# A change to a kernel

A Trainium2 kernel in raw Bass. Each change is traced through the code before it is run; then its result is given, and at the end why.

## The inputs

From the reference program:

~~~python
D_MODEL = 1024
BATCH = 1
SEQ = 128
DEPTH = 2
DEC_BATCH = 1
DEC_SEQ = 256
PAST_LEN = 128
GRID_W = 64
EPS = 1e-6
N_MOD = 6
POOL_GROUPS = 4
POOL_WINDOWS = (2, 4, 8, 16)
POOL_DIM = D_MODEL // 2
POOL_GROUP_DIM = POOL_DIM // POOL_GROUPS
ATT_HEADS = 4
ATT_QK_DIM = 64
ATT_V_DIM = 2 * ATT_QK_DIM
ATT_QK_TOTAL = ATT_HEADS * 2 * ATT_QK_DIM
ATT_DIM = ATT_HEADS * ATT_V_DIM
ROPE_BASE = 10000.0
Q_BLOCK = 128
SSD_DIM = D_MODEL // 2
SSD_HEAD_DIM = 64
SSD_HEADS = SSD_DIM // SSD_HEAD_DIM
SSD_GROUPS = 2
SSD_STATE = 128
SSD_CONV_W = 3
SSD_CHUNK = 128
SSD_XBC_DIM = SSD_DIM + 2 * SSD_GROUPS * SSD_STATE
MIX_DIM = POOL_DIM + ATT_DIM + SSD_DIM
IN_SIZES = (POOL_DIM, ATT_QK_TOTAL, ATT_QK_TOTAL, ATT_DIM, SSD_DIM, SSD_XBC_DIM, 2 * SSD_HEADS)
IN_DIM = sum(IN_SIZES)
FFN_DIM = ((8 * D_MODEL // 3 + 127) // 128) * 128
FFN_CONV_W = 3
kernel_name = 'hybrid_flow_prefix_trunk'
~~~

The reference program's inputs, by name, type and shape:

~~~text
x_prompt: float32 [1, 128, 1024]
x_sample: float32 [1, 256, 1024]
c: float32 [1, 1024]
cache_attn_k: float32 [1, 2, 128, 4, 2, 64]
cache_attn_v: float32 [1, 2, 128, 4, 128]
state_ssd: float32 [1, 2, 2, 8, 64, 128]
c_ctx: float32 [1024]
w_mod: float32 [2, 1024, 6144]
b_mod: float32 [2, 6144]
norm1_g: float32 [2, 1024]
w_in: float32 [2, 1024, 3600]
pool_w: float32 [2, 4, 128, 128]
pool_scale: float32 [2, 512]
att_lambda: float32 [2, 4, 64]
att_subln_g: float32 [2, 128]
ssd_conv_w: float32 [2, 3, 1024]
ssd_conv_b: float32 [2, 1024]
ssd_dt_bias: float32 [2, 2, 8]
ssd_A_log: float32 [2, 2, 8]
ssd_D: float32 [2, 8]
ssd_norm_g: float32 [2, 512]
w_gate: float32 [2, 1024, 3072]
b_gate: float32 [2, 3072]
w_branch: float32 [2, 1536, 1024]
w_out: float32 [2, 1024, 1024]
norm2_g: float32 [2, 1024]
ffn_w_up: float32 [2, 1024, 5632]
ffn_conv_w: float32 [2, 3, 5632]
ffn_conv_b: float32 [2, 5632]
ffn_w_down: float32 [2, 2816, 1024]
final_norm_g: float32 [1024]
~~~

## The kernel

This version passes the check below. Parts that the changes do not touch are left out, as marked.

~~~python
from contextlib import ExitStack
import numpy as np
import concourse.bass as bass
from concourse import mybir
F32 = mybir.dt.float32
F32R = mybir.dt.float32r
ALU = mybir.AluOpType
ACT = mybir.ActivationFunctionType
AX = mybir.AxisListType
P = 128
D = 1024
KT = D // P
DEPTH = 2
SEQ, LAT, PAST = 128, 256, 128
GRID_W = 64
EPS = 1e-6
# ... lines 17 to 22 stand in the diff
QK = 64
SCALE = QK ** -0.5
SSD_H, SSD_P, SSD_G = 8, 64, 2
# ... lines 26 to 30 left out
FT = FFN // P
NEG = -1e30
TINY = 1e-37
XBC, UU, QQ, KK, VV, ZZ, GATE, BRANCH, OUT, UP, DOWN = (
    "xbc", "u", "q", "k", "v", "z", "gate", "branch", "out", "up", "down")
GROUPS = ([(XBC, j) for j in range(8)] + [(UU, j) for j in range(4)] + [(QQ, j) for j in range(4)]
          + [(KK, j) for j in range(4)] + [(VV, c) for c in range(NCH)] + [(ZZ, j) for j in range(4)]
          + [(GATE, j) for j in range(24)] + [(BRANCH, j) for j in range(24)]
          + [(OUT, j) for j in range(8)] + [(UP, j) for j in range(2 * FT)] + [(DOWN, j) for j in range(8)])
NG = len(GROUPS)
G_OF = {g: i for i, g in enumerate(GROUPS)}
BANKS = 4
# ... lines 43 to 45 left out
UNITS = ([(XBC, j, 0) for j in range(8)] + [(UU, j, 0) for j in range(4)] + [(QQ, j, 0) for j in range(4)]
# ... lines 47 to 49 left out
         + [(DOWN, j, c) for j in range(8) for c in range(3)])
NU = len(UNITS)
U_OF = {u: i for i, u in enumerate(UNITS)}
# ... lines 53 to 55 left out
POOLED_SQ = KT - 2
MODT = 6 * KT
MOD_HEAD = 2 * KT
MOD_G2 = 5 * KT
UP0 = U_OF[(UP, 0, 0)]
# ... lines 61 to 68 left out
for _u in range(DEPTH * NU):
# ... lines 70 to 78 left out
def joint_place(u):
    return next((u - u0 for u0 in (0, UP0) if u0 <= u < u0 + JOINT), None)
def updates(u):
    kind, _j, part = UNITS[u]
    return kind == OUT or kind == DOWN and part == 2
def closing_unit(g):
    kind, j = GROUPS[g]
    return U_OF[{VV: (VV, 0, 3), BRANCH: (BRANCH, j - j % 2, 0), DOWN: (DOWN, j, 2)}.get(kind, (kind, j, 0))]
def lo_number(n):
    return LO_NUMBER[n]
def done_after(u):
    kind, j, part = UNITS[u]
# ... lines 91 to 94 left out
    if kind == DOWN:
        return [G_OF[(DOWN, j)]] if part == 2 else []
    return [G_OF[(kind, j)]]
def mod_places():
    tiles = [(l, m) for l in range(DEPTH) for m in range(MODT)][MOD_HEAD:]
# ... lines 100 to 106 stand in the diff
MOD_PLACES = mod_places()
G2_LAST = [max(u for (_l, u), t in MOD_PLACES.items() if t == (lw, MODT - 1)) for lw in range(DEPTH)]
def mod_after(l, u):
    return MOD_PLACES.get((l, u))
MODS = [(l, u) for l in range(DEPTH) for u in range(NU) if mod_after(l, u)]
MOD_NO = {lu: i for i, lu in enumerate(MODS)}
MOD_LEAD = 4
def stream_order():
    order = []
    for n in range(DEPTH * NU + MOD_LEAD):
        if n < DEPTH * NU:
# ... lines 118 to 125 left out
for _u, (_k, _j, _c) in enumerate(UNITS):
    COLS[_u] = P * (DOWN_CUTS[_c][1] - DOWN_CUTS[_c][0]) if _k == DOWN else P * KT
# ... lines 128 to 135 left out
NBIAS = DEPTH * (MODT + KT)
TAB = {}
_at = 0
for _name, _n in (("ident", P), ("eps", 1), ("sel", 16), ("ones", P), ("le", P), ("ge", P), ("gt", P), ("lt", P),
# ... lines 140 to 146 left out
NMISC = 15
NCONV = 8 + 2 * FT
M_DT, M_DTT, M_SM, M_PW, M_ATT, M_SSD, M_N2 = 1, 2, 3, 4, 8, 12, 14
S_TASKS = ((0, 0), (1, 1), (2, 0), (2, 1))
ROTATE_SLOTS = (0, 1, 2, 3, 5, 6)
SLOT_PW, SLOT_X, SLOT_A, SLOT_S, SLOT_Y = 4, 14, 15, 17, 19
SLOT_BD = {4: (0, 1), 7: (2, 3)}
SLOT_WDC = 7
# ... lines 155 to 160 stand in the diff
    return y_ if rest == 0 and 0 <= y_ < NY else None
def norm_number(l, nth):
    return 2 * l + nth - 1
def count(l, per, i):
    return l * per + i + 1
class Steps:
    def __init__(self, eng, sem):
        self.eng, self.sem, self.n = eng, sem, 0
    def then(self, ins):
        ins.then_inc(self.sem, 1)
        self.n += 1
        self.eng.wait_ge(self.sem, self.n)
def tables():
# ... lines 174 to 179 left out
    put("ones", 1.0)
# ... lines 181 to 213 left out
def build(nc, wstream, whead, par, bias, tab, xs, xp, cvec, cvec_rows, kc, vc, st0, fng, y, newk, newv, news):
    ctx = ExitStack()
    with ctx:
        def sb(name, shape, dt=F32, where=ctx):
            return where.enter_context(nc.sbuf_tensor(name, shape, dt))
        def sem(name):
            return ctx.enter_context(nc.semaphore(name))
# ... lines 221 to 227 left out
        with ExitStack() as a:
            gates = sb("gates", [P, 24, T], where=a)
# ... lines 230 to 237 left out
        with ExitStack() as a:
            ah = sb("ah", [P, FT, T], F32R, where=a)
            al = sb("al", [P, FT, T], F32R, where=a)
        with ExitStack() as a:
            junk_front = sb("junk_front", [P, 2, D], where=a)
        with ExitStack() as a:
# ... lines 244 to 246 left out
        with ExitStack() as a:
            head = sb("head", [P, MOD_HEAD, P * KT], where=a)
        sb("main_region", [P, 24 * T + 8 * T + 4 * T + 4 * UW + HEADS * T])
        with ExitStack() as a:
# ... lines 251 to 255 left out
        with ExitStack() as a:
# ... lines 257 to 260 left out
            with ExitStack() as b:
# ... lines 262 to 264 left out
        with ExitStack() as a:
            junk_ffn = sb("junk_ffn", [P, 2, D], where=a)
            sq0 = sb("sq0", [P, KT, T], where=a)
# ... lines 268 to 273 stand in the diff
        sb("mixer_region", [P, 2 * KT * T + 2 * D])
        with ExitStack() as a:
            ada = sb("ada", [P, NCH, 2, 32], where=a)
# ... lines 277 to 279 left out
        th = sb("th", [P, 2, T])
        with ExitStack() as a:
            bd = sb("bd", [P, 4, P], F32R, where=a)
        sqa = sb("sqa", [P, T])
        rs = sb("rs", [P, T])
# ... lines 285 to 287 left out
        mod = sb("mod", [P, MODT, 2])
        macc = sb("macc", [P, MODT, 2])
# ... lines 290 to 308 left out
        with ExitStack() as a:
# ... lines 310 to 314 left out
        fg = sb("fg", [P, KT])
# ... lines 316 to 320 left out
        misc = ctx.enter_context(nc.psum_tensor("misc", [P, 512], F32))
        mix5 = ctx.enter_context(nc.psum_tensor("mix5", [P, 512], F32))
        mix6 = ctx.enter_context(nc.psum_tensor("mix6", [P, 512], F32))
        mix7 = ctx.enter_context(nc.psum_tensor("mix7", [P, 512], F32))
        dtc = gates[:, 13, :]
# ... lines 326 to 331 stand in the diff
            return prm[:, at:at + n]
        wdt = prm_("wdt", 0, KT * 16).rearrange("p (k c) -> p k c", k=KT)
        def tab_(name):
            at, n = TAB[name]
            return tb[:, at:at + n]
        ident, ones, le, ge, gt, lt = (tab_(n) for n in ("ident", "ones", "le", "ge", "gt", "lt"))
# ... lines 338 to 350 left out
        fg_in = sem("fg_in")
# ... lines 352 to 361 left out
        mod_used = sem("mod_used")
# ... lines 363 to 369 left out
        misc_done = sem("misc_done")
        att_ss = sem("att_ss")
        z_ss = sem("z_ss")
        zeroed = sem("zeroed")
        sq_done = sem("sq_done")
        sq_sum = sem("sq_sum")
# ... lines 376 to 381 stand in the diff
        x_new = sem("x_new")
        cv_init = sem("cv_init")
        cv_done = sem("cv_done")
# ... lines 385 to 436 left out
        gb_done = sem("gb_done")
        mg_done = sem("mg_done")
# ... lines 439 to 445 stand in the diff
        pool_step = sem("pool_step")
        SP_N1, SP_OP, SP_OT, SP_Z, SP_MG, SP_N2, SP_FF = 0, 8, 12, 16, 20, 28, 36
        NSPLIT = SP_FF + FT
        F_N1, F_MG, F_N2, F_FF = 0, 8, 16, 24
        NFULL = F_FF + FT
# ... lines 451 to 459 left out
        def group_read(eng, l, g):
            kind, j = GROUPS[g]
            s_, per, i = {XBC: (cv_done, NCONV, j), UP: (cv_done, NCONV, 8 + j), UU: (u_in, 4, j), QQ: (qk_in, 8, j),
                          KK: (qk_in, 8, HEADS + j), VV: (v_in, NCH, j), ZZ: (z_done, 4, j), GATE: (g_done, 24, j),
                          BRANCH: (gb_done, 24, j), OUT: (x_new, 16, j), DOWN: (x_new, 16, KT + j)}[kind]
            eng.wait_ge(s_, count(l, per, i))
        def misc_read(eng, l, i):
            if i == 0 or i == M_N2:
                eng.wait_ge(rs_ready, count(l, 2, i == M_N2))
            elif i == M_DT:
                eng.wait_ge(dt_in, l + 1)
            elif i == M_DTT:
                eng.wait_ge(dt_raw, l + 1)
            elif i == M_SM:
                eng.wait_ge(sm_done, l + 1)
            elif i < M_ATT:
                eng.wait_ge(op_done, count(l, 4, i - M_PW))
            elif i < M_SSD:
# ... lines 478 to 482 left out
        def _(sp):
            sp.dma_start(cs[:, :], cvec).then_inc(cs_in, 16)
            sp.dma_start(bm[:, :], bias).then_inc(cs_in, 16)
            sp.dma_start(tb[:, 0:TAB_FIRST], tab[:, 0:TAB_FIRST]).then_inc(ones_in, 16)
            def load_head(j):
                sp.dma_start(head[:, 2 * j:2 * j + 2, :], whead[j].rearrange("p (a c) -> p a c", a=2)) \
                    .then_inc(head_in[j], 16)
            load_head(0)
            sp.dma_start(x[:, :, 0:LAT], xs).then_inc(x_in, 16)
            sp.dma_start(x[:, :, CTX0:T], xp).then_inc(x_in, 16)
            for j in range(1, KT // 2):
                load_head(j)
            for i, (l, kind, u) in enumerate(STREAM):
                if i == JOINT:
                    for j in range(KT // 2, KT):
                        load_head(j)
                    sp.dma_start(tb[:, TAB_FIRST:NTAB], tab[:, TAB_FIRST:NTAB]).then_inc(tab_in, 16)
                if kind == "w":
                    if l or u >= NRAW:
                        wait_lo(sp, l * NU + u - NRAW)
                    sp.dma_start(raw[:, raw_slot(u), 0:COLS[u]], wstream[i, :, 0:COLS[u]]) \
                        .then_inc(raw_in[raw_slot(u)], 16)
                else:
                    n = MOD_NO[l, u]
# ... lines 507 to 512 stand in the diff
            nc.gpsimd.memset(cv[:, :, :], 0.0).then_inc(zeroed, 1)
            nc.gpsimd.memset(cpad[:, :, :], 0.0).then_inc(zeroed, 1)
            def sum_square(j, n):
                if j >= POOLED_SQ:
                    return
                pool.wait_ge(sq_done, KT + (KT - 1) * n + j + 1)
                if j == 0:
                    nc.gpsimd.tensor_copy(sqa[:, :], th[:, 0, :]).then_inc(sq_sum, 1)
                else:
                    pool.wait_ge(sq_sum, POOLED_SQ * n + j)
                    nc.gpsimd.tensor_tensor(sqa[:, :], sqa[:, :], th[:, j % 2, :], ALU.add).then_inc(sq_sum, 1)
# ... lines 524 to 541 left out
            def pooling(l, j):
                tmp = [gates[:, 20:22, :].rearrange("p a t -> p (a t)")[:, 0:UW],
# ... lines 544 to 557 left out
                for (a, b), u0 in zip(SEGS, (ULAT, UCTX)):
# ... lines 559 to 563 left out
                    ins = nc.gpsimd.tensor_tensor(out[:, a:b], out[:, a:b], ut[:, j, u0:u0 + n], ALU.subtract)
# ... lines 565 to 570 left out
            pool.dma_start(fg[:, :], fng).then_inc(fg_in, 16)
            for l in range(DEPTH):
                if l:
                    pool.wait_ge(mod_used, sum(lu[0] < l for lu in MODS))
# ... lines 575 to 577 left out
                for u in range(NU):
                    if u == OUT0:
                        pool.wait_ge(mod_used, sum(lu < (l, UP0) for lu in MODS))
# ... lines 581 to 604 left out
                    if BRANCH0 + 5 <= u < BRANCH0 + 9:
                        for j in (2 * (u - BRANCH0 - 5), 2 * (u - BRANCH0 - 5) + 1):
                            pool.wait_ge(gb_done, count(l, 24, KT + j))
                            nc.gpsimd.tensor_tensor(gates[:, j, :], gates[:, j, :], gates[:, KT + j, :], ALU.add) \
# ... lines 609 to 613 left out
                    if OUT0 <= u < UP0:
                        if u == OUT0:
                            pool.wait_ge(misc_done, count(l, NMISC, 0))
                        sum_square(u - OUT0, norm_number(l, 1))
                    if u == DOWN0 + 2 and l + 1 < DEPTH:
                        pool.wait_ge(h_full, count(l, NFULL, NFULL - 1))
                        load_params(l + 1)
                    if u >= DOWN0 and UNITS[u][2] == 2:
# ... lines 622 to 631 stand in the diff
        @block.tensor
        def _(pe):
            mm = nc.tensor.matmul
            def mean_squares(l, i):
# ... lines 636 to 646 stand in the diff
                        last = mm(acc[2 * v + k // 4][:, P * (k % 4):P * (k % 4) + P],
                                  cpad[:, k, v:v + 1].to_broadcast([P, P]), ident, start=True, stop=True)
                    last.then_inc(rows_made, 1)
            def shift_pair(p):
# ... lines 651 to 654 left out
                for k in range(KT):
                    g = k % 4
                    last = mm(mix6[32 * g:32 * g + 32, 0:2 * P], cpad[:, k, :], head[:, 4 * p:4 * p + 3:2, P * k:P * k + P],
                              start=(k < 4), stop=(k >= 4))
                last.then_inc(part_done, 1)
            def shift_sums(p):
# ... lines 661 to 663 left out
                for i in range(2):
                    last = mm(shift_bank[p][:, 2 * i:2 * i + 2], part[:, P * i:P * i + P], tab_("sel")[:, 0:2],
                              start=True, stop=True)
                last.then_inc(head_done, 1)
            def first_squares():
                for j in range(KT):
                    pe.wait_ge(sq_done, j + 1)
                    last = mm(mz, ones, sq0[:, j, :], start=(j == 0), stop=(j == KT - 1))
                last.then_inc(misc_done, 1)
            def misc_turn(l, i):
                if i:
                    misc_read(pe, l, i - 1)
                elif l:
# ... lines 677 to 681 left out
            def unit(l, u):
# ... lines 683 to 691 left out
                if kind == VV:
                    for c in range(NCH):
                        g = G_OF[(VV, c)]
                        bank = acc[g % BANKS] if part else open_bank(g)
# ... lines 696 to 701 left out
                elif kind == BRANCH:
                    b = j // KT
                    src = ((hh, hl, 0), (hh, hl, 4), (osh, osl, 0))[b]
                    for jj in range(2):
                        g = G_OF[(BRANCH, j + jj)]
                        bank = open_bank(g)
# ... lines 708 to 715 left out
                elif kind == DOWN:
                    g = G_OF[(DOWN, j)]
                    k0, k1 = DOWN_CUTS[part]
                    bank = open_bank(g) if part == 0 else acc[g % BANKS]
# ... lines 720 to 724 left out
                else:
                    g = G_OF[(kind, j)]
                    bank = open_bank(g)
# ... lines 728 to 735 left out
            def joint(l, u0, split0):
# ... lines 737 to 771 left out
                mm(banks[0][:, 0:T], w1, hl[:, KT - 1, :], start=False, stop=True).then_inc(unit_used, 1)
# ... lines 773 to 775 left out
            def time_steps(l):
# ... lines 777 to 784 left out
                last.then_inc(misc_done, 1)
            def time_transposes(l):
# ... lines 787 to 790 left out
                last.then_inc(misc_done, 1)
            def cumulative(l):
# ... lines 793 to 803 left out
                last.then_inc(misc_done, 1)
# ... lines 805 to 899 left out
            def mixers(l, s):
# ... lines 901 to 912 left out
                if SLOT_PW <= s < SLOT_PW + 4:
# ... lines 914 to 916 left out
                    mm(mz, prm_("plw", P * j, P), gates[:, 16 + j, :], start=True, stop=True).then_inc(misc_done, 1)
# ... lines 918 to 921 left out
                if SLOT_A <= s < SLOT_A + HEADS:
# ... lines 923 to 925 left out
                    mm(mz, ones, rst[:, h, :], start=True, stop=True).then_inc(misc_done, 1)
# ... lines 927 to 932 left out
                if SLOT_RMS <= s < SLOT_RMS + 2:
# ... lines 934 to 937 left out
                    mm(mz, ones, rst[:, 2 * g + 1, :], start=False, stop=True).then_inc(misc_done, 1)
# ... lines 939 to 946 left out
            for l in range(DEPTH):
                if l:
                    mean_squares(l, 0)
                for u in range(NU):
                    if u in (0, UP0):
                        if u:
                            mean_squares(l, M_N2)
                        joint(l, u, SP_N2 if u else SP_N1)
                    elif u not in (1, 2, UP0 + 1, UP0 + 2):
# ... lines 956 to 958 left out
            mean_squares(DEPTH, 0)
        @block.scalar
        def _(act):
            af = nc.scalar.activation
            step = Steps(act, act_step)
            eps = tab_("eps")
            def hi(l, u):
                act.wait_ge(raw_in[raw_slot(u)], raw_value(l, u))
                if l * NU + u >= NHL:
                    act.wait_ge(unit_used, l * NU + u - NHL + 1)
# ... lines 969 to 981 stand in the diff
                af(dst, src, ACT.Copy).then_inc(h_hi, 1)
            def ahead(l, u):
                n = l * NU + u + AHEAD
                if n < DEPTH * NU:
                    hi(n // NU, n % NU)
            def affine(b, scale, shift0, j):
                for v, (a0, a1) in enumerate(SEGS):
                    last = af(b[:, a0:a1], b[:, a0:a1], ACT.Identity, bias=mod[:, shift0 + j, v:v + 1],
                              scale=scale[:, j, v:v + 1])
                step.then(last)
            def first_norm():
                for j in range(KT):
                    b = cv[:, j % 2, :]
                    act.wait_ge(h_full, F_N1 + j + 1)
# ... lines 996 to 1000 left out
            def prescale(l, nth):
                scale = sc2 if nth else sc1
                act.wait_ge(scale_ready, KT // 2 + 2 * l + nth)
                if nth:
# ... lines 1005 to 1007 left out
                for j in range(2):
                    for v, (a0, a1) in enumerate(SEGS):
                        last = af(ring[j][:, a0:a1], x[:, j, a0:a1], ACT.Identity, scale=scale[:, j, v:v + 1])
                    last.then_inc(prescaled, 1)
            def norm(l, nth):
# ... lines 1013 to 1021 stand in the diff
                        affine(b, scale, shift0, j)
                        high(l, None, hh[:, j, :], b)
                act.preload_act_table_set(TANH_EXP)
            def shift_part(p):
# ... lines 1026 to 1028 left out
                af(part[:, :], mix6[:, 0:2 * P], ACT.Copy).then_inc(part_in, 1)
            def params(l):
# ... lines 1031 to 1033 left out
                af(eal[:, :], prm_("alog", 0, 16), ACT.Exp)
                af(wd[:, :, 0:16], wdt, ACT.Copy).then_inc(wd_hi, 1)
                act.wait_ge(lam_sum, l + 1)
                af(lams[:, 2:4], lams[:, 0:2], ACT.Exp).then_inc(lam_exp, 1)
            def row_tanh(n, rows, junk):
                act.wait_ge(crow_in, 16 * n)
                for v in range(2):
                    af(junk[:, v, :], rows[:, v, :], ACT.Tanh, scale=0.5).then_inc(crow_tanh, 1)
            def square(n, j):
                act.wait_ge(x_new, KT * n + j + 1)
                if j >= 2:
                    act.wait_ge(sq_sum, POOLED_SQ * n + j - 1)
                af(th[:, j % 2, :], x[:, j, :], ACT.Square).then_inc(sq_done, 1)
            def evac(l, g):
                kind, j = GROUPS[g]
                bank = acc[g % BANKS]
# ... lines 1050 to 1063 left out
                elif kind == UU:
                    act.wait_ge(pads, l + 1)
                    af(ut[:, j, ULAT:ULAT + LAT], bank[:, 0:LAT], ACT.Copy)
                    af(ut[:, j, UCTX:UCTX + SEQ], bank[:, CTX0:T], ACT.Copy).then_inc(u_in, 1)
                elif kind in (QQ, KK):
                    dst = qt[:, j, :] if kind == QQ else kt_[:, j, PAST:PAST + T]
                    af(dst, bank[:, 0:T], ACT.Copy).then_inc(qk_in, 1)
                elif kind == VV:
                    af(vv[:, 1 + j, :], bank[:, :], ACT.Copy).then_inc(v_in, 1)
                elif kind == ZZ:
# ... lines 1074 to 1077 left out
                    af(th[:, j % 2, :], bank[:, 0:T], ACT.Tanh, scale=0.5).then_inc(z_tanh, 1)
                elif kind == GATE:
                    if j >= 16:
                        act.wait_ge(op_done, count(l, 4, 3))
                    if j >= LATE_TILE:
                        act.wait_ge(mod_used, MOD_NO[l, LATE[-1]] + 1)
                    af(gates[:, j, :], bank[:, 0:T], ACT.Tanh, bias=bgh[:, j:j + 1], scale=0.5).then_inc(g_done, 1)
            def conv_silu(l, g):
                kind, j = GROUPS[g]
                n = j if kind == XBC else 8 + j
                if kind == XBC or kind == UP and j % 2 == 0:
                    act.wait_ge(cv_done, count(l, NCONV, n))
                    b_ = j % 2
                    if kind == UP and j:
                        act.wait_ge(h_full, count(l, NFULL, F_FF + j // 2 - 1))
                    af(th[:, b_, :], cv[:, b_, :], ACT.Tanh).then_inc(cv_tanh, 1)
            def probabilities(l, i):
# ... lines 1095 to 1099 left out
                for m_, bank in enumerate((mix5, mix6)):
                    last = af(pr[:, i % 2, m_, 0:nk], bank[:, 0:nk], ACT.Exp, bias=nmb[:, i % 2, m_:m_ + 1],
                              scale=SCALE, accum_out=rsm[:, i % 2, m_:m_ + 1])
                last.then_inc(exp_done, 1)
            def mixers(l, s):
                if 2 <= s < NATT + 2:
# ... lines 1106 to 1110 left out
                    af(ot[:, h, CHUNK0[t]:CHUNK0[t] + P], mix5[:, 3 * P:4 * P], ACT.Copy).then_inc(o_done, 1)
                if 1 <= s < NATT + 1:
# ... lines 1113 to 1117 left out
                    af(at_[:, i % 2, 0:n], mix7[:, 0:n], ACT.Copy).then_inc(at_done, 1)
                if s < NATT:
                    probabilities(l, s)
                if s == 0:
                    act.wait_ge(misc_done, count(l, NMISC, M_DT))
                    af(dtc[0:32, :], mz[0:32, :], ACT.Copy).then_inc(dt_in, 1)
                if s == 2:
                    act.wait_ge(dt_raw, l + 1)
                    step.then(af(dte[:, :], dte[:, :], ACT.Exp))
                    af(dte[:, :], dte[:, :], ACT.Ln, bias=1.0).then_inc(dt_log, 1)
                if s == 3:
                    act.wait_ge(sm_done, l + 1)
                    af(ede[:, :], sm[:, 48:144], ACT.Exp).then_inc(ede_done, 1)
# ... lines 1131 to 1137 left out
                if SLOT_X <= s < SLOT_X + NCH:
# ... lines 1139 to 1141 left out
                    af(bg[:, c, :], mix6[:, :], ACT.Copy).then_inc(xt_in, 1)
                if SLOT_A <= s < SLOT_A + HEADS:
                    h = s - SLOT_A
                    if h == HEADS - 1:
                        act.preload_act_table_set(LN_EXP)
                        act.wait_ge(dt_floor, l + 1)
                        af(dte[:, :], dte[:, :], ACT.Ln).then_inc(ln_done, 1)
                    act.wait_ge(misc_done, count(l, NMISC, M_ATT + h))
                    af(rst[:, h, :], mz, ACT.Copy).then_inc(att_ss, 1)
                    if h == HEADS - 1:
                        act.wait_ge(att_ss, count(l, HEADS, h))
                        step.then(af(rst[:, :, :], rst[:, :, :], ACT.Ln, bias=eps, scale=1.0 / P))
                        af(rst[:, :, :], rst[:, :, :], ACT.Exp, scale=-0.5).then_inc(ors_done, 1)
                if SLOT_S + 2 <= s < SLOT_S + 4:
# ... lines 1156 to 1159 left out
                    af(end_state[k - 2], mix7[:, :], ACT.Copy).then_inc(st_done, 1)
                if scan_task(s) is not None:
# ... lines 1162 to 1169 left out
                    af(ee[:, :, :], ee[:, :, :], ACT.Exp).then_inc(e_done, 1)
# ... lines 1171 to 1174 left out
                if SLOT_RMS <= s < SLOT_RMS + 2:
                    g = s - SLOT_RMS
                    act.wait_ge(misc_done, count(l, NMISC, M_SSD + g))
                    af(rst[:, 2 * g, :], mz, ACT.Copy).then_inc(z_ss, 1)
# ... lines 1179 to 1187 left out
            for v in range(2):
                act.wait_ge(rows_made, v + 1)
                af(crow[:, v, :], rows_ps[:, v, :], ACT.Copy, scale=2.0).then_inc(crow_ready, 1)
            act.wait_ge(x_in, 32)
            act.wait_ge(zeroed, 2)
            for j in range(KT):
                af(sq0[:, j, :], x[:, j, :], ACT.Square).then_inc(sq_done, 1)
            act.preload_act_table_set(LN_EXP)
            act.wait_ge(ones_in, 16)
            for l in range(DEPTH):
# ... lines 1198 to 1210 left out
                for u in range(NU):
                    if u == UP0:
                        inv_rms(l, M_N2, D)
# ... lines 1214 to 1216 left out
                    if u == PREP and l + 1 < DEPTH:
                        params(l + 1)
                    if UNITS[u] in ((OUT, 4, 0), (DOWN, 4, 2)):
# ... lines 1220 to 1230 left out
                    for g in done:
                        kind, j = GROUPS[g]
                        if kind in (XBC, UP):
                            conv_silu(l, g)
                            if kind == UP and j % 2:
                                high(l, F_FF + j // 2, ah[:, j // 2, :], cv[:, 1, :])
# ... lines 1237 to 1242 stand in the diff
                                prescale(l + 1, 0)
                        if kind == BRANCH and j >= 2 * KT:
                            high(l, F_MG + j - 2 * KT, mh[:, j - 2 * KT, :], cv[:, j % 2, :])
# ... lines 1246 to 1263 left out
            inv_rms(DEPTH, 0, D)
        @block.vector
        def _(dve):
            ts, tt, stt = nc.vector.tensor_scalar, nc.vector.tensor_tensor, nc.vector.scalar_tensor_tensor
            step = Steps(dve, dve_step)
            def lo(l, u):
# ... lines 1270 to 1273 left out
                tt(wl[:, s, 0:n], raw[:, raw_slot(u), 0:n], wh[:, s, 0:n].bitcast(F32), ALU.subtract).then_inc(lo_done, 1)
            def low(l, i, dst, src, high_):
                dve.wait_ge(h_hi, count(l, NSPLIT, i))
                tt(dst, src, high_.bitcast(F32), ALU.subtract).then_inc(h_lo, 1)
            def ahead(l, u):
                n = l * NU + u + AHEAD
                if n < DEPTH * NU:
                    lo(n // NU, n % NU)
            def norm(l, nth):
                split0, shift0 = (SP_N2, 3 * KT) if nth else (SP_N1, 0)
# ... lines 1284 to 1289 stand in the diff
                        dve.wait_ge(h_lo, count(l, NSPLIT, split0 + j - 4))
                    tt(ring[j % 4], x[:, j, :], rs[:, :], ALU.mult).then_inc(h_full, 1)
                def low_tile(j):
                    if j >= 2:
                        low(l, split0 + j, hl[:, j, :], ring[j % 4], hh[:, j, :])
                        return
                    dve.wait_ge(h_hi, count(l, NSPLIT, split0 + j))
                    for v, (a0, a1) in enumerate(SEGS):
# ... lines 1298 to 1304 stand in the diff
                    full(j)
                    low_tile(j - 2)
                low_tile(KT - 2)
                low_tile(KT - 1)
            def first_norm(p):
                for j in (2 * p, 2 * p + 1):
# ... lines 1311 to 1313 left out
                    else:
                        dve.wait_ge(rs_ready, 1)
                    tt(cv[:, j % 2, :], x[:, j, :], rs[:, :], ALU.mult).then_inc(h_full, 1)
            def rows_silu(n, rows, junk):
                for v in range(2):
                    dve.wait_ge(crow_tanh, 2 * n + v - 1)
                    stt(out=rows[:, v, :], in0=junk[:, v, :], scalar=1.0, in1=rows[:, v, :], op0=ALU.add,
                        op1=ALU.mult).then_inc(crow_ready, 1)
                dve.wait_ge(crow_ready, 2 * n + 2)
            def modulation(l, u):
# ... lines 1324 to 1327 left out
                junk, rows = (junk_front, crow) if u < MIX0 else (junk_late, crow_late) if u < UP0 else (junk_ffn, crow)
                dve.wait_ge(mod_in[n % NMOD], 16 * (n // NMOD + 1))
                for v in range(2):
                    last = stt(out=junk[:, v, :], in0=rawm[:, n % NMOD, :], scalar=1.0, in1=rows[:, v, :], op0=ALU.mult,
                               op1=ALU.mult, accum_out=macc[:, m, v:v + 1])
                last.then_inc(mod_used, 1)
                dve.wait_ge(mod_used, n + 1)
# ... lines 1335 to 1353 left out
            def scale_pair(p):
# ... lines 1355 to 1357 left out
                tt(mod[:, j0:j1, :], shift_bank[p][:, 0:4].rearrange("p (t v) -> p t v", v=2),
                   bm[:, j0:j1].unsqueeze(2).to_broadcast([P, 2, 2]), ALU.add).then_inc(mod_read, 1)
# ... lines 1360 to 1376 left out
            def taps(l, g):
# ... lines 1378 to 1382 left out
                bank = acc[g % BANKS]
# ... lines 1384 to 1391 left out
            def conv_result(l, g):
# ... lines 1393 to 1401 left out
                else:
                    dve.wait_ge(cv_out, count(l, 8 + FT, 8 + j // 2))
                    dve.wait_ge(cv_done, count(l, NCONV, 8 + j))
                    tt(cv[:, 1, :], th[:, 0, :], cv[:, 1, :], ALU.mult).then_inc(h_full, 1)
            def rotate(l, kind, j):
                b = gates[:, 14 + (kind == KK), 0:LAT]
# ... lines 1408 to 1410 left out
                step.then(nc.vector.stream_shuffle(b, dst, swap))
                tt(dst, dst, cos, ALU.mult)
                step.then(tt(b, b, sin, ALU.mult))
                tt(dst, dst, b, ALU.add).then_inc(qk_done, 1)
            def branch(l, g):
# ... lines 1416 to 1423 left out
                stt(out=gates[:, j, :], in0=gates[:, j, :], scalar=1.0, in1=acc[g % BANKS][:, 0:T],
                    op0=ALU.add, op1=ALU.mult).then_inc(gb_done, 1)
                if b == 2:
# ... lines 1427 to 1429 left out
                        dve.wait_ge(h_hi, count(l, NSPLIT, SP_MG + jj - 2))
                    tt(cv[:, j % 2, :], gates[:, jj, :], gates[:, j, :], ALU.add).then_inc(h_full, 1)
                    low_merged.append(jj)
# ... lines 1433 to 1448 stand in the diff
                nc.vector.reduce_max(mxb[:, i % 2, 0:1], mix5[:, 0:nk], AX.X)
                step.then(nc.vector.reduce_max(mxb[:, i % 2, 1:2], mix6[:, 0:nk], AX.X))
# ... lines 1451 to 1453 left out
            def softmax_mix(l, i):
                nk = PAST + LAT if i % NCH < 2 else SEQ
                dve.wait_ge(exp_done, count(l, NATT, i))
                step.then(nc.vector.reciprocal(rcp[:, 0:2], rsm[:, i % 2, :]))
                step.then(tt(rcp[:, 2:3], rcp[:, 1:2], nlam[:, :], ALU.mult))
                p0, p1 = pr[:, i % 2, 0, 0:nk], pr[:, i % 2, 1, 0:nk]
                step.then(ts(p1, p1, rcp[:, 2:3], None, ALU.mult))
                stt(out=p0, in0=p0, scalar=rcp[:, 0:1], in1=p1, op0=ALU.mult, op1=ALU.add).then_inc(a_done, 1)
            def weighted(l, k):
# ... lines 1463 to 1470 left out
                tt(xw[:, :].rearrange("p (h q) -> p h q", h=SSD_H), xt[:, c, :].rearrange("p (h q) -> p h q", h=SSD_H),
                   w_.unsqueeze(2).to_broadcast([P, SSD_H, SSD_P]), ALU.mult).then_inc(xw_done, 1)
            def enter_state(l, k):
# ... lines 1474 to 1477 left out
                step.then(tt(hst[:, 2 + k, :].rearrange("p (h q) -> p h q", h=SSD_H),
                             hst[:, d, :].rearrange("p (h q) -> p h q", h=SSD_H),
                             tot.unsqueeze(2).to_broadcast([P, SSD_H, SSD_P]), ALU.mult))
                tt(hst[:, 2 + k, :], hst[:, 2 + k, :], mix7[:, :], ALU.add).then_inc(st_done, 1)
# ... lines 1482 to 1521 left out
            def mixers_a(l, s):
                if s < NATT:
                    softmax_max(l, s)
                if s == 1:
                    dve.wait_ge(misc_done, count(l, NMISC, M_DTT))
# ... lines 1527 to 1531 left out
                if s == 3:
                    dve.wait_ge(misc_done, count(l, NMISC, M_SM))
                    nc.vector.tensor_copy(sm[:, :], mz[:, 0:144])
                    step.then(nc.vector.tensor_copy(csh_[0:96, :], mz[0:96, 2 * P:3 * P]))
                    tt(csl[0:96, :], mz[0:96, 2 * P:3 * P], csh_[0:96, :].bitcast(F32), ALU.subtract).then_inc(sm_done, 1)
                if SLOT_PW <= s < SLOT_PW + 4:
                    j = s - SLOT_PW
                    dve.wait_ge(misc_done, count(l, NMISC, M_PW + j))
                    ts(ut[:, j, 0:T], mz, prm_("pscale", j), None, ALU.mult).then_inc(op_done, 1)
# ... lines 1541 to 1623 left out
            for l in range(DEPTH):
# ... lines 1625 to 1646 left out
                for u in range(NU):
# ... lines 1648 to 1669 left out
                    for g in done:
# ... lines 1671 to 1677 left out
                        if kind == ZZ:
                            dve.wait_ge(z_tanh, count(l, 4, j))
                            stt(out=zz[:, j, :], in0=th[:, j % 2, :], scalar=1.0, in1=acc[g % BANKS][:, 0:T],
                                op0=ALU.add, op1=ALU.mult).then_inc(z_done, 1)
                        if kind in (OUT, DOWN):
# ... lines 1683 to 1695 left out
                    if u == MIX0 - 1:
                        summed(l, MOD_HEAD, MOD_HEAD + KT)
                        step.then(ts(g1h[:, :, :], mod[:, 2 * KT:3 * KT, :], 0.5, None, ALU.mult))
                    if u == LATE_DONE:
                        summed(l, MOD_HEAD + KT, MOD_G2)
                        scale_of(sc2, prm_("n2g", 0, KT), 4 * KT).then_inc(scale_ready, 1)
                    if u == G2_LAST[l]:
# ... lines 1703 to 1711 stand in the diff
    c0 = {UU: 0, QQ: 512, KK: 1024, VV: 1536, ZZ: 2048, XBC: 2560}
    w_in, w_gate, w_branch, w_out, w_up, w_down = (_tiles(w) for w in (w_in, w_gate, w_branch, w_out, w_up, w_down))
    out = {}
    for what, n in [("mod", m) for m in range(MODT)] + [("w", u) for u in range(NU)]:
        if what == "mod":
            a = w_mod[:, P * n:P * n + P].T
        else:
# ... lines 1719 to 1722 left out
            elif kind in c0:
                a = w_in[:, :, c0[kind] + P * j:c0[kind] + P * j + P]
            elif kind == GATE:
                a = w_gate[:, :, col]
            elif kind == BRANCH:
# ... lines 1728 to 1730 left out
            elif kind == OUT:
                a = w_out[:, :, col]
            elif kind == UP:
# ... lines 1734 to 1739 left out
def kernel(**inputs):
# ... lines 1741 to 1768 left out
    units = [_stream(*(v[k][l] for k in ("w_in", "w_gate", "w_branch", "w_out", "ffn_w_up", "ffn_w_down", "w_mod")))
# ... lines 1770 to 1804 left out
    yt = res["out_y_dram"].transpose(2, 1, 0).reshape(T, D)
# ... lines 1806 to 1809 left out
~~~

## The check

Each version is built for the chip and then run in the instruction-level simulator with its race detector on. The run must end, and the outputs must be finite and agree with the reference within bounds. A version can fail by a data race, a semaphore race, a deadlock, NaN or inf, wrong values, a read of memory that it has not written, or a refusal by the build. The simulator fills memory that was never written with NaN and refuses most reads of bytes that still belong to an earlier tile.

## Change 1, to the kernel above

~~~diff
--- before.py
+++ after.py
@@ -17,6 +17,7 @@
 CTX0 = LAT
 T = CTX0 + SEQ
 SEGS = ((0, LAT), (CTX0, T))
+(A0, A1), (B0, B1) = SEGS
 CHUNK0 = (0, P, CTX0)
 NCH = 3
 HEADS = 4
@@ -100,7 +101,7 @@
     units = []
     for l in range(DEPTH):
         units += [(l, u) for u in EARLY] + [(l, u) for u in FRONT if u not in ROTATED] + [(l, u) for u in LATE]
-        units += [(l, UP0 + 5 * i + 4) for i in range(MODT - MOD_G2)]
+        units += [(l, UP0 + 5 * i + 7) for i in range(MODT - MOD_G2)]
         if l + 1 < DEPTH:
             units += [(l, DOWN0 + i) for i in range(MOD_HEAD + 2) if i not in (8, 17)]
     return dict(zip(units, tiles, strict=True))
@@ -155,6 +156,8 @@
 POOLING = (UU0 + 4, UU0 + 6, UU0 + 9, UU0 + 12)
 Y_SLOTS = 2
 SLOT_RMS = SLOT_Y + Y_SLOTS * NY + 1
+Y_PAIRS = (KT - 2) // 2
+Y_POOL = KT - 2
 SLOT_SPLIT = U_OF[(GATE, 23, 0)] - MIX0
 def scan_task(s, lag=0):
     y_, rest = divmod(s - lag - SLOT_Y, Y_SLOTS)
@@ -268,6 +271,8 @@
             cpad = sb("cpad", [P, KT, 32], where=a)
             part = sb("part", [P, 2 * P], where=a)
         with ExitStack() as a:
+            yt = sb("yt", [P, KT, T], where=a)
+        with ExitStack() as a:
             mh = sb("mh", [P, KT, T], F32R, where=a)
             ml = sb("ml", [P, KT, T], F32R, where=a)
             crow = sb("crow", [P, 2, D], where=a)
@@ -326,6 +331,7 @@
         end_state = [b[:, :, :].rearrange("p a t -> p (a t)")[:, 0:4 * P] for b in (th, cv)]
         shift_bank = (mix7, mix5, mix7, mix5)
         mz = misc[:, 0:T]
+        SUM_BANKS = (misc, mix5)
         ring = [cv[:, 0, :], cv[:, 1, :], th[:, 0, :], th[:, 1, :]]
         def prm_(name, i=0, n=1):
             at = PAR[name][0] + i
@@ -376,6 +382,9 @@
         sq_last = sem("sq_last")
         prescaled = sem("prescaled")
         rs_ready = sem("rs_ready")
+        sum_half = sem("sum_half")
+        rs_half = sem("rs_half")
+        full_half = sem("full_half")
         h_full = sem("h_full")
         h_hi = sem("h_hi")
         h_lo = sem("h_lo")
@@ -439,7 +448,9 @@
         k_out = sem("k_out")
         v_out = sem("v_out")
         st_out = sem("st_out")
+        y_scaled = sem("y_scaled")
         y_ready = sem("y_ready")
+        y_pooled = sem("y_pooled")
         y_out = sem("y_out")
         dve_step = sem("dve_step")
         act_step = sem("act_step")
@@ -507,6 +518,14 @@
                     if n >= NMOD:
                         sp.wait_ge(mod_used, n - NMOD + 1)
                     sp.dma_start(rawm[:, n % NMOD, :], wstream[i, :, :]).then_inc(mod_in[n % NMOD], 16)
+            for i in range(Y_PAIRS):
+                sp.wait_ge(y_ready, i + 1)
+                sp.dma_start(y[:, 2 * i:2 * i + 2, :], yt[:, 2 * i:2 * i + 2, :]).then_inc(y_out, 16)
+            sp.wait_ge(y_pooled, 1)
+            sp.dma_start(y[:, Y_POOL, :], yt[:, Y_POOL, :]).then_inc(y_out, 16)
+            sp.wait_ge(y_ready, Y_PAIRS + 1)
+            sp.dma_start(y[:, KT - 1, :], yt[:, KT - 1, :]).then_inc(y_out, 16)
+            sp.wait_ge(y_out, 16 * (Y_PAIRS + 2))
         @block.gpsimd
         def _(pool):
             step = Steps(pool, pool_step)
@@ -622,10 +641,9 @@
                         if u == DOWN0 + 2:
                             pool.wait_ge(misc_done, count(l, NMISC, M_N2))
                         sum_square(UNITS[u][1], norm_number(l + 1, 0))
-            for j in range(KT):
-                pool.wait_ge(y_ready, j + 1)
-                pool.dma_start(y[:, j, :], gates[:, j, :]).then_inc(y_out, 16)
-            pool.wait_ge(y_out, 16 * KT)
+            pool.wait_ge(y_scaled, Y_POOL + 1)
+            pool.wait_ge(rs_ready, 2 * DEPTH + 1)
+            nc.gpsimd.tensor_tensor(yt[:, Y_POOL, :], yt[:, Y_POOL, :], rs[:, :], ALU.mult).then_inc(y_pooled, 1)
             pool.wait_ge(st_out, 32 * DEPTH)
             pool.wait_ge(k_out, 16 * DEPTH)
             pool.wait_ge(v_out, 16 * DEPTH)
@@ -636,11 +654,15 @@
                 n = norm_number(l, i == M_N2)
                 misc_turn(l, i)
                 pe.wait_ge(sq_sum, POOLED_SQ * (n + 1))
-                mm(mz, ones, sqa[:, :], start=True, stop=False)
+                for (a0, a1), bank in zip(SEGS, SUM_BANKS):
+                    mm(bank[:, a0:a1], ones, sqa[:, a0:a1], start=True, stop=False)
                 pe.wait_ge(sq_done, KT + (KT - 1) * (n + 1))
-                mm(mz, ones, th[:, (KT - 2) % 2, :], start=False, stop=False)
-                pe.wait_ge(sq_last, n + 1)
-                mm(mz, ones, th[:, (KT - 1) % 2, :], start=False, stop=True).then_inc(misc_done, 1)
+                for (a0, a1), bank in zip(SEGS, SUM_BANKS):
+                    mm(bank[:, a0:a1], ones, th[:, (KT - 2) % 2, a0:a1], start=False, stop=False)
+                pe.wait_ge(sq_last, 2 * n + 1)
+                mm(mz[:, A0:A1], ones, th[:, (KT - 1) % 2, A0:A1], start=False, stop=True).then_inc(sum_half, 1)
+                pe.wait_ge(sq_last, 2 * n + 2)
+                mm(mix5[:, B0:B1], ones, th[:, (KT - 1) % 2, B0:B1], start=False, stop=True).then_inc(misc_done, 1)
             def conditioning_rows():
                 for v in range(2):
                     for k in range(KT):
@@ -969,13 +991,21 @@
                 s, n = (l * NU + u) % NHL, COLS[u]
                 af(wh[:, s, 0:n], raw[:, raw_slot(u), 0:n], ACT.Copy).then_inc(hi_done, 1)
             def inv_rms(l, i, n):
-                act.wait_ge(misc_done, count(l, NMISC, i))
+                if i == 0 and l == 0:
+                    act.wait_ge(misc_done, count(l, NMISC, i))
+                    step.then(af(rs[:, :], mz, ACT.Ln, bias=eps, scale=1.0 / n))
+                    af(rs[:, :], rs[:, :], ACT.Exp, scale=-0.5).then_inc(rs_ready, 1)
+                    return
                 if i:
                     act.wait_ge(h_full, count(l, NFULL, F_N1 + KT - 1))
-                elif l:
+                else:
                     act.wait_ge(h_full, count(l - 1, NFULL, F_N2 + KT - 1))
-                step.then(af(rs[:, :], mz, ACT.Ln, bias=eps, scale=1.0 / n))
-                af(rs[:, :], rs[:, :], ACT.Exp, scale=-0.5).then_inc(rs_ready, 1)
+                act.wait_ge(sum_half, norm_number(l, i == M_N2) + 1)
+                step.then(af(rs[:, A0:A1], mz[:, A0:A1], ACT.Ln, bias=eps, scale=1.0 / n))
+                af(rs[:, A0:A1], rs[:, A0:A1], ACT.Exp, scale=-0.5).then_inc(rs_half, 1)
+                act.wait_ge(misc_done, count(l, NMISC, i))
+                step.then(af(rs[:, B0:B1], mix5[:, B0:B1], ACT.Ln, bias=eps, scale=1.0 / n))
+                af(rs[:, B0:B1], rs[:, B0:B1], ACT.Exp, scale=-0.5).then_inc(rs_ready, 1)
             def high(l, full, dst, src):
                 if full is not None:
                     act.wait_ge(h_full, count(l, NFULL, full))
@@ -1013,9 +1043,14 @@
                 scale, shift0 = (sc2, 3 * KT) if nth else (sc1, 0)
                 for j in range(KT):
                     b = ring[j % 4]
-                    act.wait_ge(h_full, count(l, NFULL, (F_N2 if nth else F_N1) + j))
+                    if j == 0:
+                        act.wait_ge(full_half, norm_number(l, nth) + 1)
+                    else:
+                        act.wait_ge(h_full, count(l, NFULL, (F_N2 if nth else F_N1) + j))
                     if j < 2:
                         for v, (a0, a1) in enumerate(SEGS):
+                            if j == 0 and v:
+                                act.wait_ge(h_full, count(l, NFULL, (F_N2 if nth else F_N1) + j))
                             last = af(hh[:, j, a0:a1], b[:, a0:a1], ACT.Identity, bias=mod[:, shift0 + j, v:v + 1])
                         last.then_inc(h_hi, 1)
                     else:
@@ -1237,6 +1272,11 @@
                         if kind in (OUT, DOWN):
                             if j < KT - 1:
                                 square(2 * l + (kind == DOWN), j)
+                            if kind == DOWN and l + 1 == DEPTH and j < KT - 1:
+                                if j == 0:
+                                    act.wait_ge(fg_in, 16)
+                                    act.wait_ge(mod_used, len(MODS))
+                                af(yt[:, j, :], x[:, j, :], ACT.Copy, scale=fg[:, j:j + 1]).then_inc(y_scaled, 1)
                             if (kind, j) == (OUT, 2):
                                 prescale(l, 1)
                             if (kind, j) == (DOWN, KT - 2) and l + 1 < DEPTH:
@@ -1284,6 +1324,12 @@
                 def full(j):
                     if j < 2:
                         dve.wait_ge(prescaled, 2 * norm_number(l, nth) + j + 1)
+                        if j == 0:
+                            dve.wait_ge(rs_half, norm_number(l, nth) + 1)
+                            tt(ring[0][:, A0:A1], ring[0][:, A0:A1], rs[:, A0:A1], ALU.mult).then_inc(full_half, 1)
+                            dve.wait_ge(rs_ready, 2 * l + nth + 1)
+                            tt(ring[0][:, B0:B1], ring[0][:, B0:B1], rs[:, B0:B1], ALU.mult).then_inc(h_full, 1)
+                            return
                         tt(ring[j], ring[j], rs[:, :], ALU.mult).then_inc(h_full, 1)
                         return
                     if j >= 4:
@@ -1298,7 +1344,6 @@
                         last = stt(out=hl[:, j, a0:a1], in0=ring[j][:, a0:a1], scalar=mod[:, shift0 + j, v:v + 1],
                                    in1=hh[:, j, a0:a1].bitcast(F32), op0=ALU.add, op1=ALU.subtract)
                     last.then_inc(h_lo, 1)
-                dve.wait_ge(rs_ready, 2 * l + nth + 1)
                 full(0)
                 full(1)
                 for j in range(2, KT):
@@ -1433,16 +1478,22 @@
             def update(l, g):
                 kind, j = GROUPS[g]
                 group_done(dve, l, g)
+                n = 2 * l + (kind == DOWN)
                 for v, (a0, a1) in enumerate(SEGS):
                     gate = g1h[:, j, v:v + 1] if kind == OUT else mod[:, 5 * KT + j, v:v + 1]
                     last = stt(out=x[:, j, a0:a1], in0=acc[g % BANKS][:, a0:a1], scalar=gate, in1=x[:, j, a0:a1],
                                op0=ALU.mult, op1=ALU.add)
-                last.then_inc(x_new, 1)
-                n = 2 * l + (kind == DOWN)
-                if j == KT - 1:
-                    dve.wait_ge(sq_sum, POOLED_SQ * (n + 1))
-                    dve.wait_ge(x_new, KT * (n + 1))
-                    tt(th[:, j % 2, :], x[:, j, :], x[:, j, :], ALU.mult).then_inc(sq_last, 1)
+                    if j < KT - 1:
+                        continue
+                    if v:
+                        last.then_inc(x_new, 1)
+                        dve.wait_ge(x_new, KT * (n + 1))
+                    else:
+                        step.then(last)
+                        dve.wait_ge(sq_sum, POOLED_SQ * (n + 1))
+                    tt(th[:, j % 2, a0:a1], x[:, j, a0:a1], x[:, j, a0:a1], ALU.mult).then_inc(sq_last, 1)
+                if j < KT - 1:
+                    last.then_inc(x_new, 1)
             def softmax_max(l, i):
                 nk = PAST + LAT if i % NCH < 2 else SEQ
                 dve.wait_ge(s_done, count(l, NATT, i))
@@ -1703,9 +1754,12 @@
                         summed(l, MOD_G2, MODT)
             dve.wait_ge(fg_in, 16)
             dve.wait_ge(rs_ready, 2 * DEPTH + 1)
-            for j in range(KT):
-                stt(out=gates[:, j, :], in0=x[:, j, :], scalar=fg[:, j:j + 1], in1=rs[:, :], op0=ALU.mult,
-                    op1=ALU.mult).then_inc(y_ready, 1)
+            for i in range(Y_PAIRS):
+                dve.wait_ge(y_scaled, 2 * i + 2)
+                b = yt[:, 2 * i:2 * i + 2, :]
+                tt(b, b, rs[:, :].unsqueeze(1).to_broadcast([P, 2, T]), ALU.mult).then_inc(y_ready, 1)
+            stt(out=yt[:, KT - 1, :], in0=x[:, KT - 1, :], scalar=fg[:, KT - 1:KT], in1=rs[:, :], op0=ALU.mult,
+                op1=ALU.mult).then_inc(y_ready, 1)
 def _tiles(a):
     return a.reshape(-1, P, a.shape[-1]).transpose(1, 0, 2)
 def _stream(w_in, w_gate, w_branch, w_out, w_up, w_down, w_mod):
~~~

### Trace

1. Inventory, in diff order.
- `(A0, A1), (B0, B1) = SEGS`: constants 0, 256, 256, 384.
- `mod_places`: second gate's modulation tiles move from UP0+5i+4 to UP0+5i+7.
- `Y_PAIRS` = 3, `Y_POOL` = 6.
- `yt` [P,8,384] is a new overlay beside `mh/ml/crow` and `junk_ffn/sq0/cpad/part`.
- `SUM_BANKS = (misc, mix5)`; new semaphores `sum_half`, `rs_half`, `full_half`, `y_scaled`, `y_pooled`.
- SP gains the y DMAs; GpSimd loses them and multiplies tile 6.
- PE `mean_squares` is split by segment over two banks, with `sq_last` at 2n+1 and 2n+2.
- ACT `inv_rms` and `norm` are split; ACT prescales `yt`.
- DVE `full(0)`, `update` and the final loop change.

2. Modulation places. MODT-MOD_G2 = 48-40 = 8, so u = UP0+7, +12, ..., +42. FFN_DIM is 2816, FT = 22, and there are 44 UP units, so DOWN0 = UP0+44. The last place lies before DOWN0, no key repeats, and the strict zip keeps its count. G2_LAST becomes UP0+42, so `summed(l, MOD_G2, MODT)` runs before the first DOWN update reads `mod[:, 5*KT + j]`. Could SP stall on `mod_used, n - NMOD + 1`? The density near DOWN0 is no greater than the existing consecutive run DOWN0+i. Part of `stream_order` is left out, so its exact lead cannot be recomputed.

3. Overlay sizes in floats. `yt` covers 0 to 3071, exactly `mh`; `ml` is 3072 to 6143, and `crow` starts at 6144. On the other overlay `junk_ffn` is 0 to 2047 and `sq0` is 2048 to 5119. The region holds 8192, so no space is added. The first write to `yt` is ACT at (DOWN,0) of layer 1. Are the old users finished? `act.wait_ge(mod_used, len(MODS))` covers every `junk_ffn` write, since layer 1 has no mods past UP0+42. `square` has just waited x_new ≥ 8·3+1, which needs all OUT updates, hence all OUT matmuls on `mh` and the low splits feeding them. `sq0` was read before the first norm. The overlay is ordered. Whether left-out lines also use the name `yt` cannot be seen.

4. Sum of squares on DVE. For j=7, v=0: stt writes x[7,A], `step.then(last)` waits for it, then `sq_sum` ≥ 6(n+1) shows GpSimd has consumed th[1] of j=5. The square of A gives sq_last 2n+1. For v=1: stt increments x_new to 8(n+1), the wait follows, and the square of B gives 2n+2. For j<7 the increment still follows both segments. x_new is raised once per tile. Does the earlier `sq_sum` wait make a cycle? The six sums need only x tiles 0 to 5, already updated, so it does not.

5. PE, n = 0, 1, 2, 3. `misc[:,0:256]` and `mix5[:,256:384]` each get one start=True, one middle and one stop=True. The groups lie in different banks, so neither start clears the other's written bits, which is the hazard the Trainium skill's PSUM page describes. sum_half reaches n+1; misc_done still rises once per call. Visible `sq_last` users have the doubled count; others, if left out, cannot be checked.

6. Is mix5 free? `misc_turn` guards only misc. Before mean_squares(0,14), mix5's visible readers are DVE `reduce_max`, ACT Exp, the `ot` copy, and the layer-0 shift sums. Each feeds the mixer outputs or the modulation that the OUT updates need, and the PE waits `sq_sum`, produced from those updates. Before mean_squares(1,0) the reader is ACT's Ln of B in the preceding norm; `misc_turn` waits rs_ready ≥ 2, which that norm's final Exp raises. Next, layer 1's attention scores write mix5; they need Q and K from the joint units, which need tiles normalised after rs_ready. Every visible reuse is ordered.

7. Bank conflict: ACT reads misc A after sum_half while PE writes the last mix5 matmul. These are separate banks. ACT reads mix5 B only after misc_done, PE's last write there.

8. inv_rms counts. (0,14): norm_number 0, sum_half ≥ 1, misc_done ≥ 15. (1,0): number 1, ≥ 2 and ≥ 16. (1,14): number 2, ≥ 3 and ≥ 30. (2,0): number 3, ≥ 4 and ≥ 31. All match the increments. Old `rs` readers are covered by the retained h_full waits. (0,0) keeps the whole-width path matching `first_squares`. rs_ready still ends at 5.

9. DVE full(0). prescaled ≥ 2n+1, rs_half ≥ n+1, A product, full_half; then rs_ready ≥ 2l+nth+1, B product, h_full. ACT meanwhile writes rs B only, which is disjoint from A. full(1) and the rest follow the rs_ready wait. ring[3] = th[1] is overwritten after rs_ready, hence after PE's misc_done. Tile 0's low part waits for h_hi, raised after ACT has seen both full_half and h_full.

10. ACT norm at j=0. full_half ≥ norm_number+1, values 1, 2, 3 for (0,1), (1,0), (1,1), matching one increment each. Segment A is read while DVE may write segment B; v=1 waits h_full. hh's former readers ended before the sums existed. No overlap remains.

11. Final scaling on ACT: j = 0..6 raise y_scaled to 7. x[j] was awaited in `square`, and fg by fg_in ≥ 16. `ACT.Copy` with a [P,1] scale: the ScalarE page allows scale as an immediate or a per-partition pointer, and no bias pointer is given. The skill's note on special Copy operand handling gives no refusal, so a small doubt stays.

12. Final products. DVE pairs wait y_scaled 2, 4, 6, multiply yt[2i:2i+2] by rs broadcast to [P,2,384], shapes equal, y_ready 1, 2, 3. Tile 7 is stt from x[7], awaited by its own x_new wait, y_ready 4. GpSimd waits y_scaled ≥ 7 and rs_ready ≥ 5, and works on SBUF only. Is rs A covered by rs_ready alone? Exp A precedes Exp B on ACT, whose queue the skill calls strict FIFO, and a completed Ln B lies between them.

13. SP DMAs: pairs 0 to 2 on y_ready 1 to 3, tile 6 on y_pooled, tile 7 on y_ready 4. Together they cover tiles 0 to 7 once. Five DMAs give 80 = 16·(3+2), and only the full total is waited, so the shared count cannot pass early. The removed GpSimd waits belonged to the removed DMAs; its other output waits stay. SP reaches this code after the stream, so it holds nothing back.

14. Weighing. No printed line gives a fault. The riskiest new access is PE's write of mix5[:,256:384], ordered by `pe.wait_ge(sq_sum, POOLED_SQ * (n + 1))` and by the rs_ready wait in `misc_turn`; next is `yt` over `junk_ffn`, closed by `act.wait_ge(mod_used, len(MODS))`. The remaining risks are left-out users of sq_last and the pointer scale on Copy. The forecast is a pass.

Verdict before the run: it passes the check (chance of passing: 86 in 100).

### Result

The version passed the check. It also gave the right result on a Trainium2 chip.

## Why change 1 passed

A near version failed with a data race:

~~~text
PsumBankConflict: PSUM bank conflict (core 0): Activation READ(misc) and the earlier PE WRITE(misc) both use PSUM bank 4, partitions 0-31, and nothing orders them: the earlier instruction is PE instruction #1996 and engine Activation is only synchronized with PE instructions through #1993.
Prior Instruction I-3482 :  PE Matmult wait:S[sq_last]>=2 out=[dt.float32@misc_set+256:[[512, 128], [1, 128]]] in=[dt.float32@th_set+640:[[768, 128], [1, 128]], dt.float32@tb_set+145:[[1629, 128], [1, 128]]] start_tensor_calc=False stop_tensor_calc=True tile_size=(128, 128) tile_position=(0, 0)  update:S[misc_done]++1
[cut]
~~~

From that version to this one:

~~~diff
--- before.py
+++ after.py
@@ -332,4 +332,5 @@
         shift_bank = (mix7, mix5, mix7, mix5)
         mz = misc[:, 0:T]
+        SUM_BANKS = (misc, mix5)
         ring = [cv[:, 0, :], cv[:, 1, :], th[:, 0, :], th[:, 1, :]]
         def prm_(name, i=0, n=1):
@@ -654,14 +655,13 @@
                 misc_turn(l, i)
                 pe.wait_ge(sq_sum, POOLED_SQ * (n + 1))
-                for v, (a0, a1) in enumerate(SEGS):
-                    mm(mz[:, a0:a1], ones, sqa[:, a0:a1], start=True, stop=False)
-                    if v == 0:
-                        pe.wait_ge(sq_done, KT + (KT - 1) * (n + 1))
-                    mm(mz[:, a0:a1], ones, th[:, (KT - 2) % 2, a0:a1], start=False, stop=False)
-                    pe.wait_ge(sq_last, 2 * n + v + 1)
-                    last = mm(mz[:, a0:a1], ones, th[:, (KT - 1) % 2, a0:a1], start=False, stop=True)
-                    if v == 0:
-                        last.then_inc(sum_half, 1)
-                last.then_inc(misc_done, 1)
+                for (a0, a1), bank in zip(SEGS, SUM_BANKS):
+                    mm(bank[:, a0:a1], ones, sqa[:, a0:a1], start=True, stop=False)
+                pe.wait_ge(sq_done, KT + (KT - 1) * (n + 1))
+                for (a0, a1), bank in zip(SEGS, SUM_BANKS):
+                    mm(bank[:, a0:a1], ones, th[:, (KT - 2) % 2, a0:a1], start=False, stop=False)
+                pe.wait_ge(sq_last, 2 * n + 1)
+                mm(mz[:, A0:A1], ones, th[:, (KT - 1) % 2, A0:A1], start=False, stop=True).then_inc(sum_half, 1)
+                pe.wait_ge(sq_last, 2 * n + 2)
+                mm(mix5[:, B0:B1], ones, th[:, (KT - 1) % 2, B0:B1], start=False, stop=True).then_inc(misc_done, 1)
             def conditioning_rows():
                 for v in range(2):
@@ -1005,5 +1005,5 @@
                 af(rs[:, A0:A1], rs[:, A0:A1], ACT.Exp, scale=-0.5).then_inc(rs_half, 1)
                 act.wait_ge(misc_done, count(l, NMISC, i))
-                step.then(af(rs[:, B0:B1], mz[:, B0:B1], ACT.Ln, bias=eps, scale=1.0 / n))
+                step.then(af(rs[:, B0:B1], mix5[:, B0:B1], ACT.Ln, bias=eps, scale=1.0 / n))
                 af(rs[:, B0:B1], rs[:, B0:B1], ACT.Exp, scale=-0.5).then_inc(rs_ready, 1)
             def high(l, full, dst, src):
~~~

The riskiest point is the overlap that the split creates. ACT starts on segment A after `sum_half`, while PE still has segment B's last product to write after `sq_last` reaches 2n+2. Here A accumulates in `misc` and B in `mix5`: `SUM_BANKS = (misc, mix5)`, PE ends B with `mm(mix5[:, B0:B1], ...)`, and ACT reads `mix5[:, B0:B1]` only after `misc_done`.

The near version put both segments in `mz`, a view of `misc`. The message names PE #1996 (I-3482) waiting `S[sq_last]>=2` and writing 128 columns at `misc_set+256`. That is segment B at n = 0. ACT was ordered with PE only through #1993; its read is likely `af(rs[:, A0:A1], mz[:, A0:A1], ACT.Ln, ...)`, which has waited only `sum_half`. The columns are disjoint, but the bank is the same.

The deciding rule is in the message and in the Trainium skill's PSUM page: different engines must be ordered per bank and quadrant, not per address.

Borrowing `mix5` is safe as printed: its visible mixer readers feed the x tiles behind `pe.wait_ge(sq_sum, POOLED_SQ * (n + 1))`. Later sums also depend on x updates that follow the previous norm's read of B.

The trace in hindsight. The forecast was right. Step 7 decided it, with step 6 covering the reuse of `mix5`. One statement in step 6 is false: "they need Q and K from the joint units". The joint call stands for units 0, 1 and 2, all XBC; the Q units are 12 to 15. Layer 1's scores still depend on tiles normalised after `rs_ready`, so the conclusion stands. The value `rs_ready ≥ 2` in `misc_turn` rested on left-out lines, as did part of the stream order in step 2. The pass in the simulator and the right result on the chip settle step 11's doubt about a pointer scale on `ACT.Copy` for this use. The checked run also met no fault from left-out users of `sq_last` or the moved modulation places.

To carry over. When a reduction is split so that one engine reads the first part while TensorE still writes the second, check that the parts lie in different PSUM banks (or different quadrants), since disjoint columns do not help. Then trace every earlier and later user of the borrowed bank.
